# A change to a kernel

A Trainium2 kernel in Tile. Each change is traced through the code before it is run; then its result is given, and at the end why.

## The inputs

From the reference program:

~~~python
D_MODEL = 1024
BATCH = 1
SEQ = 2048
DEPTH = 2
GRID_W = 64
CTX_LEN = 256
D_CHUNK = D_MODEL // 4
D_ATTN = D_MODEL // 2
D_LRU = D_MODEL // 4
D_MIX = D_CHUNK + D_ATTN + D_LRU
CHUNK = 128
A_GROUPS = 4
A_GDIM = D_CHUNK // A_GROUPS
HEAD_DIM = 64
N_HEADS = D_ATTN // HEAD_DIM
N_KV_HEADS = N_HEADS // 4
GQA_GROUP = N_HEADS // N_KV_HEADS
D_KV = N_KV_HEADS * HEAD_DIM
Q_BLOCK = 128
ROPE_THETA = 10000.0
LRU_BLOCKS = 4
LRU_BDIM = D_LRU // LRU_BLOCKS
CONV_W = 4
LRU_C = 8.0
N_DIR = 2
IN_SPLITS = (D_CHUNK, D_CHUNK, D_CHUNK,
             D_ATTN, D_KV, D_KV, D_ATTN,
             D_LRU, D_LRU)
IN_OFFSETS = tuple(int(s) for s in np.cumsum(IN_SPLITS)[:-1])
D_IN = int(sum(IN_SPLITS))
ALPHA = (2.0 * DEPTH) ** 0.25
BETA = (8.0 * DEPTH) ** -0.25
LN_EPS = 1e-6
RMS_EPS = 1e-6
kernel_name = "hybrid_parallel_groups_dit_block"
_first_inputs = setup_inputs
_narrow_inputs = setup_inputs
~~~

The reference program's inputs, by name, type and shape:

~~~text
x: float32 [1, 2048, 1024]
c: float32 [1, 1024]
ctx: float32 [1, 256, 1024]
c_ctx: float32 [1024]
w_ada: float32 [2, 1024, 3072]
b_ada: float32 [2, 3072]
w_in: float32 [2, 1024, 2560]
a_norm_g: float32 [2, 256]
a_norm_b: float32 [2, 256]
a_ws: float32 [2, 4, 128, 128]
a_bs: float32 [2, 4, 128]
q_norm_g: float32 [2, 64]
k_norm_g: float32 [2, 64]
conv_w: float32 [2, 4, 256]
conv_b: float32 [2, 256]
lru_wr: float32 [2, 2, 4, 64, 64]
lru_br: float32 [2, 2, 256]
lru_wi: float32 [2, 2, 4, 64, 64]
lru_bi: float32 [2, 2, 256]
lru_lam: float32 [2, 2, 256]
w_o: float32 [2, 1024, 1024]
ln_g: float32 [2, 1024]
ln_b: float32 [2, 1024]
~~~

## The kernel

This version passes the check below. Parts that the changes do not touch are left out, as marked.

~~~python
import math
from contextlib import ExitStack
from types import SimpleNamespace
import concourse.bass as bass
import concourse.tile as tile
from concourse import mybir
from concourse._compat import with_exitstack
F32 = mybir.dt.float32
F16 = mybir.dt.float16
BF16 = mybir.dt.bfloat16
I32 = mybir.dt.int32
AF = mybir.ActivationFunctionType
OP = mybir.AluOpType
AX = mybir.AxisListType.X
PSUM = bass.MemoryType.PSUM
DRAM = bass.MemoryType.DRAM
D = 1024
KC = 8
SEQ = 2048
CTX = 256
TB = 256
NB = 1 + SEQ // TB
NKT = (CTX + SEQ) // 128
D_IN = 2560
ALPHA = (2.0 * 2) ** 0.25
LN_EPS = 1e-6
RMS_EPS = 1e-6
WS = 256.0
def rows_bcast(src, n, parts=128):
    return bass.AP(tensor=src.tensor, offset=src.offset, ap=[[0, parts], [1, n]])
class Router:
    def __init__(self, open_pool, groups):
        self.by = {}
        for i, tags in enumerate(groups):
            pool = open_pool(i)
            for t in tags.split():
                self.by[t] = pool
    def tile(self, shape, dtype, name, tag=None, bufs=None):
        kw = {} if bufs is None else {"bufs": bufs}
        return self.by[tag or name].tile(shape, dtype, name=name, tag=tag or name, **kw)
# ... lines 41 to 46 left out
):
    nc = tc.nc
    DEPTH = w_in.shape[0]
    V, S, G, T = nc.vector, nc.scalar, nc.gpsimd, nc.tensor
    cst = ctx.enter_context(tc.tile_pool(name="cst", bufs=1))
    dr = ctx.enter_context(tc.tile_pool(name="dr", bufs=1, space=DRAM))
    idF = cst.tile([128, 128], F32, name="idF")
    idH = cst.tile([128, 128], F16, name="idH")
    nhalf = cst.tile([128, 32], F32, name="nhalf")
    vcs = cst.tile([128, KC, 2], F32, name="vcs")
    adaT = [[cst.tile([128, KC, 2], F32, name=f"adaT{l}{j}") for j in range(2)] for l in range(DEPTH)]
    gate_d = [dr.tile([2, D], F32, name=f"gate_d{l}") for l in range(DEPTH)]
    x1_d = dr.tile([SEQ, D], F32, name="x1_d")
    c1_d = dr.tile([CTX, D], F32, name="c1_d")
    KK = cst.tile([128, 2, NKT, 128], F16, name="KK")
    KB = cst.tile([65, 2, NKT, 128], F16, name="KB")
    VX = cst.tile([128, NKT, 2, 130], F16, name="VX")
    MZ = [cst.tile([128, 2, 65], F16, name=f"MZ{i}") for i in range(3)]
    def rsq(pool, dst, src, scale, eps, n):
        t = pool.tile([128, n], F32, name="rsq_t", tag=f"rsq{n}", bufs=2)
        G.tensor_scalar(t, src, scale, eps, op0=OP.mult, op1=OP.add)
        G.tensor_tensor(dst, t, nhalf[:, :n], op=OP.pow)
    def consts_late():
        V.memset(nhalf, -0.5)
        V.tensor_copy(idH, idF)
        V.memset(VX[:, :, :, 128:129], 1.0)
        for m in MZ:
            V.memset(m, 0.0)
        G.memset(KB[64:65], 1.0)
    def ada_start():
        with tc.tile_pool(name="c0", bufs=1) as p, tc.tile_pool(name="c0p", bufs=1, space=PSUM) as pp:
            craw = p.tile([16, 128], F32, name="craw")
# ... lines 79 to 81 left out
            for j in range(2):
                for k in range(KC):
                    w = p.tile([128, 2, 512], F32, name=f"wada{j}{k}")
# ... lines 85 to 88 left out
            for j in range(2):
                bt = p.tile([2, D], F32, name=f"bt{j}")
                nc.scalar.dma_start(bt, rows_bcast(b_ada[0, j * D:(j + 1) * D], D, 2))
                bts.append(bt)
            iot = p.tile([128, 128], I32, name="iot")
# ... lines 94 to 96 left out
            cps = pp.tile([128, 2, KC], F32, name="cps")
            T.transpose(cps.rearrange("p i k -> p (i k)"), craw, idF[:16, :16])
            V.tensor_copy(vcs, cps.rearrange("p i k -> p k i"))
            for j in range(2):
                acc = pp.tile([2, 2, 512], F32, name=f"acc{j}")
# ... lines 102 to 104 left out
                row = p.tile([2, D], F32, name=f"row{j}")
                V.scalar_tensor_tensor(row, acc.rearrange("p a b -> p (a b)"), float(j), bts[j],
                                       op0=OP.add, op1=OP.add)
                tp = pp.tile([128, KC, 2], F32, name=f"tp{j}")
# ... lines 109 to 111 left out
    GRP = {"uv": (0, 512), "ag": (512, 512), "kv": (1024, 512), "bg": (1536, 512), "cc": (2048, 512)}
    def load_w(l, g, pool, stage):
        c0, w = GRP[g]
        wh = pool.tile([128, KC, w], F16, name=f"wh_{g}")
        wl = pool.tile([128, KC, w], F16, name=f"wl_{g}")
# ... lines 117 to 126 left out
    def open_ahead(l):
        def op(i):
            return wst.enter_context(tc.tile_pool(name=f"pre{l}_{i}", bufs=1, side="right", reuse_waits="tile"))
        pre[l] = Router(op, ["wh_cc wl_cc", "xhp xlp",
                             "gqk gsw ang anb lwh lwl wsh wsl pc sp t0 t1 t2 t3"][:3])
    def setup(l, stile, ptile, q):
# ... lines 133 to 140 left out
        gqk = K.gqk = pool.tile([128, 2, 64], F32, "gqk")
        q.dma_start(gqk[:, 0], rows_bcast(q_norm_g[l], 64))
        q.dma_start(gqk[:, 1], rows_bcast(k_norm_g[l], 64))
        K.ang = pool.tile([128, 256], F32, "ang")
        q.dma_start(K.ang, rows_bcast(a_norm_g[l], 256))
        K.anb = pool.tile([128, 256], F32, "anb")
# ... lines 147 to 153 left out
        pc = K.pc = pool.tile([128, 26], F32, "pc")
# ... lines 155 to 158 left out
        gsw = K.gsw = pool.tile([128, 2, 2, 2, 16], F32, "gsw")
# ... lines 160 to 163 left out
        sp = K.sp = pool.tile([128, 4], F32, "sp")
        t0, t1, t2, t3 = (pool.tile([128, 4], F32, f"t{i}") for i in range(4))
        S.activation(t0, pc[:, 0:4], AF.Abs)
        S.activation(t0, t0, AF.Exp, scale=-1.0)
        yield
        V.tensor_scalar(t1, t0, 2.0, None, op0=OP.add)
        V.reciprocal(t1, t1)
        V.tensor_tensor(t1, t1, t0, op=OP.mult)
        V.tensor_tensor(t2, t1, t1, op=OP.mult)
# ... lines 173 to 178 left out
        V.tensor_tensor(t3, t3, t1, op=OP.mult)
        V.tensor_scalar(t3, t3, 2.0, None, op0=OP.mult)
        V.tensor_scalar(t0, pc[:, 0:4], -1.0, 0.0, op0=OP.mult, op1=OP.max)
        V.tensor_tensor(t3, t3, t0, op=OP.add)
        V.tensor_scalar(sp, t3, 8.0, None, op0=OP.mult)
# ... lines 184 to 186 left out
        wsh = K.wsh = pool.tile([128, 4, 128], F16, "wsh")
        V.tensor_copy(wsh.rearrange("p g q -> p (g q)"), wsp)
        wsl = K.wsl = pool.tile([128, 4, 128], F16, "wsl")
        V.tensor_tensor(wsl.rearrange("p g q -> p (g q)"), wsp, wsh.rearrange("p g q -> p (g q)"),
                        op=OP.subtract)
        lwh = K.lwh = pool.tile([128, 2, 2, 2, 128], F16, "lwh")
        lwl = K.lwl = pool.tile([128, 2, 2, 2, 128], F16, "lwl")
# ... lines 194 to 206 left out
    def pump(gens, n):
        while n and gens:
            try:
                next(gens[0])
                n -= 1
            except StopIteration:
                gens.pop(0)
    def layer(l):
# ... lines 215 to 218 left out
        QSd = [dr.tile([128, 8, TB], F16, name=f"QSd{l}_{b}") for b in range(NB)]
        SBd = [dr.tile([128, 2, 512], F32, name=f"SBd{l}_{b}") for b in range(NB)]
        YAd = [dr.tile([128, 2, 2, TB], F16, name=f"YAd{l}_{b}") for b in range(NB)]
        YCd = [dr.tile([128, 2, 2, TB], F16, name=f"YCd{l}_{b}") for b in range(NB)]
        LRd = [dr.tile([4, 128, 2, TB], F32, name=f"LRd{l}_{b}") for b in range(NB)]
        full = lambda b: b > 0 or not last
        ysc = lambda b: 2.0 ** -4 if b else 2.0 ** -8
        lp = lctx.enter_context(tc.tile_pool(name=f"lp{l}", bufs=1))
        hbl = [None, None]
        hbc = lp.tile([128, 2], F32, name="hbc")
        def z_phase():
            st = ExitStack()
            def op(i):
                return st.enter_context(tc.tile_pool(name=f"z{l}_{i}", bufs=1, reuse_waits="tile"))
            def pop(i):
                return st.enter_context(tc.tile_pool(name=f"zps{l}_{i}", bufs=1, space=PSUM, reuse_waits="tile"))
# ... lines 235 to 238 left out
            K = SET[l]
# ... lines 240 to 242 left out
            def stage():
                t = stg[cnt[0] % len(stg)]
                cnt[0] += 1
                return zp.tile([128, 512], F32, name="wf", tag=t, bufs=dep.get(t, 1))
            order = ["cc", "ag", "kv", "uv", "bg"]
            def ada_gate():
                for h in range(2):
                    ps = pp.tile([2, 512], F32, name="gtp", tag="zps", bufs=4)
                    c0 = 2 * D + h * 512
                    for k in range(KC):
                        w = zp.tile([128, 512], F32, name="wga", tag="xm", bufs=2)
# ... lines 254 to 256 left out
                    bt = zp.tile([2, 512], F32, name="gbt", tag="sbg")
# ... lines 258 to 260 left out
            W = Wt[l]
            rxb = [None] * NB
            hfl = [None, None]
            def lru(b):
                n = TB
                rx = rxb[b]
                xr = zp.tile([128, 2, n], F32, name="xr", tag="xr")
# ... lines 268 to 274 left out
                xrh = zp.tile([128, 2, n], F16, name="xrh", tag="xrh")
                V.tensor_copy(xrh, xr)
                xrl = zp.tile([128, 2, n], F16, name="xrl", tag="xrl")
# ... lines 278 to 280 left out
                for d in range(2):
                    gt = []
                    for gi in range(2):
                        ps = pp.tile([128, 2, n], F32, name="gps", tag="zc", bufs=2)
                        g = zp.tile([128, 2, n], F32, name=f"gt{gi}", tag=f"gt{gi}", bufs=1 + gi)
# ... lines 286 to 299 left out
                    th = zp.tile([128, 2, n], F32, name="th", tag="th")
                    S.activation(th, r, AF.Tanh)
                    a = zp.tile([128, 2, n], F32, name="lra", tag="lra", bufs=2)
# ... lines 303 to 309 left out
                    if d == 0:
                        h = r
                        hc = zp.tile([128, 2], F32, name="hc", tag="hc", bufs=2)
# ... lines 313 to 332 left out
            IW = 1.0 / WS
            xT = {}
            side, sets, late = [], [], []
            def start(g):
                if next(g, 0) is None:
                    side.append(g)
            def tick():
                for g in list(side):
                    if next(g, 0) == 0:
                        side.remove(g)
            def prep(b):
                ci = 0 if b else 1
                src = x_src[(b - 1) * TB:b * TB] if b else c_src
                xh = zp.tile([128, KC, n], F16, name="xh", tag="xh", bufs=2)
                xl = zp.tile([128, KC, n], F16, name="xl", tag="xl", bufs=2)
                xn = {}
                def xload(h):
                    for t in range(2):
                        xt = zp.tile([128, 512], F32, name="xn", tag="xn", bufs=3)
                        nc.sync.dma_start(xt, src[t * 128:(t + 1) * 128, h * 512:(h + 1) * 512])
                        xn[t, h] = xt
# ... lines 354 to 356 left out
                for k2 in range(KC // 2):
# ... lines 358 to 360 left out
                    tr = pp.tile([128, 2, n], F32, name="tr", tag="tr", bufs=2)
                    xm = zp.tile([128, 2, n], F32, name="xm", tag="xm", bufs=2)
# ... lines 363 to 374 left out
            def nat(xT_b, t, g, c0=0):
                xh, xl = xT_b
                wh, wl = W[g]
                w = 512 - c0
                ps = pp.tile([128, 512], F32, name="zps", tag="zps", bufs=4)
                ts = slice(t * 128, (t + 1) * 128)
                for k in range(KC):
                    T.matmul(ps[:, :w], xh[:, k, ts], wh[:, k, c0:], start=(k == 0), stop=False)
                    T.matmul(ps[:, :w], xh[:, k, ts], wl[:, k, c0:], start=False, stop=False)
                    T.matmul(ps[:, :w], xl[:, k, ts], wh[:, k, c0:], start=False, stop=(k == KC - 1))
                return ps
            def gmlp(b, uv, sag):
                mv = zp.tile([128, 2, 2], F32, name="mv", tag="mv")
                for t in range(2):
                    s6 = zp.tile([128, 6], F32, name="s6", tag="s6", bufs=2)
                    V.bn_stats(s6, uv[:, t, 256:512])
                    V.bn_aggr(mv[:, t], s6)
                rv = zp.tile([128, 2], F32, name="rv", tag="rv")
# ... lines 393 to 399 left out
                vhl = zp.tile([128, 2, 2, 256], F16, name="vhl", tag="vhl")
# ... lines 401 to 406 left out
                ga = pp.tile([128, 4, 2, 64], F32, name="ga", tag="zps", bufs=4)
# ... lines 408 to 418 left out
                yt = pp.tile([128, 2, n], F32, name="yt", tag="tr", bufs=2)
# ... lines 420 to 422 left out
                ya = zp.tile([128, 2, 2, n], F16, name="ya", tag="vhl")
# ... lines 424 to 426 left out
            def heads(b, qk, ss):
                h0 = 0 if full(b) else 8
                nh = 10 - h0
                rs = zp.tile([128, 2, 10], F32, name="rs", tag="rs")
                rt = zp.tile([128, 2, 10], F32, name="rt", tag="rt")
# ... lines 432 to 434 left out
                if full(b):
                    QS = zp.tile([128, 8, n], F16, name="QS", tag="QS")
                kcs, qcs = [], []
                for t in range(2):
# ... lines 439 to 441 left out
                    t1 = zp.tile([128, 10, 64], F32, name="t1", tag="t1")
# ... lines 443 to 446 left out
                    else:
                        rp = zp.tile([128, 2, 64], F32, name="rp", tag="rp")
                        r0 = (b - 1) * TB + t * 128
                        nc.sync.dma_start(rp, rope[r0:r0 + 128])
                        ct = zp.tile([128, 2, 64], F32, name="ct", tag="ct")
                        G.tensor_tensor(ct, rp[:, 0:1].to_broadcast([128, 2, 64]), K.gqk, op=OP.mult)
                        sn = zp.tile([128, 2, 64], F32, name="sn", tag="sn")
                        G.tensor_tensor(sn, rp[:, 1:2].to_broadcast([128, 2, 64]),
                                        K.gsw.rearrange("p a h s f -> p a (h s f)"), op=OP.mult)
                        t2 = zp.tile([128, 10, 64], F32, name="t2", tag="t2")
# ... lines 457 to 467 left out
                    kc = zp.tile([128, 2, 3, 64], F16, name="kc", tag="kc", bufs=2)
# ... lines 469 to 471 left out
                    if full(b):
                        qc = zp.tile([128, 8, 2, 64], F16, name="qc", tag="qc", bufs=2)
# ... lines 474 to 478 left out
                for t in range(2):
# ... lines 480 to 483 left out
                    kp = pp.tile([128, 2, 2, 128], F16, name="kp", tag="tr", bufs=2)
# ... lines 485 to 489 left out
                    if full(b):
                        qp = pp.tile([128, 8, 128], F16, name="qp", tag="tr", bufs=2)
# ... lines 492 to 496 left out
            def block(b, bi):
# ... lines 498 to 500 left out
                rx = zp.tile([128, 2, n + 3], F32, name="rx", tag="rx", bufs=2)
                rxb[b] = rx
                sg = zp.tile([128, 2, n], F32, name="sg", tag="sbg")
                wh, wl = W["cc"]
                for cc in range(4 if full(b) else 2):
                    ps = pp.tile([128, n], F32, name="cps", tag="zc", bufs=2)
# ... lines 507 to 532 left out
                qk = [zp.tile([128, 10, 64], F32, name=f"qk{t}", tag="qk", bufs=2) for t in range(2)]
                ss = zp.tile([128, 2, 10], F32, name="ss", tag="ss")
                if full(b):
                    sag = zp.tile([128, 2, 256], F32, name="sag", tag="sag", bufs=2)
# ... lines 537 to 544 left out
                for t in range(2):
                    kt = 2 * b + t
                    c0 = 0 if full(b) else 256
                    ps = nat(xTb, t, "kv", c0)
                    o = 256 - c0
                    S.copy(qk[t][:, (4 if full(b) else 8):10].rearrange("p a b -> p (a b)"), ps[:, 0:o + 128])
                    pv = ps[:, o + 128:o + 256].rearrange("p (a b) -> p a b", b=64)
                    S.activation(VX[:, kt, :, 64:128], pv, AF.Copy, scale=IW)
                    V.scalar_tensor_tensor(VX[:, kt, :, 0:64], pv, IW, VX[:, kt, :, 64:128],
                                           op0=OP.mult, op1=OP.subtract)
                    sq = zp.tile([128, 10, 64], F32, name="sq", tag="t1")
                    S.activation(sq[:, h0:], qk[t][:, h0:], AF.Square)
                    V.tensor_reduce(ss[:, t, h0:], sq[:, h0:], axis=AX, op=OP.add)
                    tick()
                start(heads(b, qk, ss))
                if full(b):
                    uv = zp.tile([128, 2, 512], F32, name="uv", tag="uv")
                    for t in range(2):
                        ps = nat(xTb, t, "uv")
                        S.activation(uv[:, t], ps, AF.Gelu_apprx_tanh, scale=IW)
                        tick()
                    start(gmlp(b, uv, sag))
                    pump(late, 100)
                    for t in range(2):
                        sbg = zp.tile([128, 512], F32, name="sbg", tag="sbg")
                        ps = nat(xTb, t, "bg")
                        S.activation(sbg, ps, AF.Silu, scale=IW)
                        nc.sync.dma_start(SBd[b][:, t], sbg)
                        tick()
            border = list(range(NB)) if full(0) else [1, 0] + list(range(2, NB))
            with tc.manual_schedule(engines={nc.tensor.engine}):
                if border[0] in xpre:
                    xT[border[0]] = xpre.pop(border[0])
                else:
                    pump([prep(border[0])], 100)
                if l == 0:
                    pump([load_w(l, "cc", pre[l], stage)], 100)
                    sets.append(setup(l, lambda sh, dt, nm: zp.tile(sh, dt, nm, tag="xm", bufs=2),
                                      lambda sh, dt, nm: pp.tile(sh, dt, nm, tag="tr", bufs=2), nc.scalar))
# ... lines 584 to 589 left out
                else:
                    start(late[0])
                for bi, b in enumerate(border):
                    if l == 0 and bi == 1:
                        start(ada_gate())
                    block(b, bi)
                    while bi + 1 < NB and border[bi + 1] not in xT:
                        tick()
                while side:
                    tick()
            st.close()
        def att_phase():
            st = ExitStack()
            def op(i):
                return st.enter_context(tc.tile_pool(name=f"a{l}_{i}", bufs=1, reuse_waits="tile"))
            def pop(i):
                return st.enter_context(tc.tile_pool(name=f"aps{l}_{i}", bufs=1, space=PSUM, reuse_waits="tile"))
            p = Router(op, ["aQS aQB", "P Pl", "asb wad brow pxn pxm pm ol rc", "yB yt aya ayc", "OH OL",
                            "gB lng lnb r xw st6 amv arv anm rsq1"])
            pp = Router(pop, ["stp", "pv", "sps", "mm"])
            OH = p.tile([128, KC, D], F16, name="OH")
            OL = p.tile([128, KC, D], F16, name="OL")
            gB = p.tile([128, 2, D], F32, name="gB")
            lng = p.tile([128, D], F32, name="lng")
            lnb = p.tile([128, D], F32, name="lnb")
            PE, DV, PO = range(3)
            vt = [0.0, 0.0, 0.0]
            def use(e, cost):
                vt[e] = max(vt[e], vt[PE]) + cost
            def less_busy(cv, cg):
                v = max(vt[DV], vt[PE]) + cv <= max(vt[PO], vt[PE]) + cg
                use(DV if v else PO, cv if v else cg)
                return V if v else G
            def lru_back(p):
                items = [(b, cc) for b in ([0] if full(0) else []) + list(range(NB - 1, 0, -1)) for cc in range(2)]
                lrs = {}
                def ld(b, cc):
                    lr = lrs[b, cc] = p.tile([128, 4, TB], F32, name="lr", tag="lr", bufs=2)
                    na = 4 if b else 3
                    nc.sync.dma_start(lr[:, 0:na], LRd[b][0:na, :, cc].rearrange("a p t -> p a t"))
                ld(*items[0])
                for i, (b, cc) in enumerate(items):
                    if i + 1 < len(items):
                        ld(*items[i + 1])
                    yield
                    lr = lrs.pop((b, cc))
                    if b == 0:
                        hb = lr[:, 2]
                    else:
                        hb = p.tile([128, TB], F32, name="hb", tag=f"hb{cc}", bufs=2)
                        V.tensor_tensor_scan(hb[:, ::-1], lr[:, 2, ::-1], lr[:, 3, ::-1], hbl[cc],
                                             op0=OP.mult, op1=OP.add)
                        hbl[cc] = hb[:, 0:1]
                        use(DV, 0.35)
                    yield
                    G.tensor_tensor(lr[:, 0], lr[:, 0], hb, op=OP.add)
                    G.tensor_tensor(lr[:, 0], lr[:, 0], lr[:, 1], op=OP.mult)
                    use(PO, 1.4)
                    yield
                    yc = p.tile([128, 2, TB], F16, name="yc", tag="yc", bufs=2)
                    S.activation(yc[:, 0], lr[:, 0], AF.Copy, scale=ysc(b))
                    yield
                    V.scalar_tensor_tensor(yc[:, 1], lr[:, 0], ysc(b), yc[:, 0], op0=OP.mult, op1=OP.subtract)
                    use(DV, 0.33)
                    nc.sync.dma_start(YCd[b][:, :, cc], yc)
            def wo_prep():
                wfs = {}
                def ld(k):
                    wfs[k] = p.tile([128, D], F32, name="wof", tag="xw", bufs=2)
                    nc.sync.dma_start(wfs[k], w_o[l, k * 128:(k + 1) * 128])
                ld(0)
                ld(1)
                nc.sync.dma_start(gB[:, 0], rows_bcast(gate_d[l][0], D))
                if full(0):
                    nc.sync.dma_start(gB[:, 1], rows_bcast(gate_d[l][1], D))
                nc.sync.dma_start(lng, rows_bcast(ln_g[l], D))
                nc.sync.dma_start(lnb, rows_bcast(ln_b[l], D))
                for _ in range(3):
                    yield
                for k in range(KC):
                    S.activation(OH[:, k], wfs[k], AF.Copy, scale=WS)
                    yield
                    for q in range(2):
                        qs = slice(q * 512, (q + 1) * 512)
                        V.scalar_tensor_tensor(OL[:, k, qs], wfs[k][:, qs], WS, OH[:, k, qs],
                                               op0=OP.mult, op1=OP.subtract)
                        use(DV, 0.6)
                        yield
                    if k + 2 < KC:
                        ld(k + 2)
                G.tensor_scalar(gB[:, 0], gB[:, 0], 2.0 ** -4, 1.0, op0=OP.mult, op1=OP.mult)
                use(PO, 1.0)
            units = [(b, h) for b in range(1, NB) for h in range(8)]
            if full(0):
                first = [(0, h) for h in range(8)]
                m = len(units) - 8
                units = (units[:m + 4] + first[0:3] + units[m + 4:m + 5] + first[3:6] + units[m + 5:m + 6]
                         + first[6:8] + units[m + 6:])
            blk, sbs, yas = {}, {}, {}
            def load(b):
                QS = p.tile([128, 8, TB], F16, name="aQS", tag="aQS", bufs=2)
                nc.sync.dma_start(QS, QSd[b])
                QB = p.tile([65, 8, TB], F16, name="aQB", tag="aQB", bufs=2)
                nc.sync.dma_start(QB[0:64], QSd[b][0:64])
                blk[b] = (QS, QB)
            def load_sb(b):
                sb = p.tile([128, 2, 512], F32, name="asb", tag="asb", bufs=2)
                nc.sync.dma_start(sb, SBd[b])
                sbs[b] = sb
            def load_ya(b):
                ya = p.tile([128, 2, 2, TB], F16, name="aya", tag="aya", bufs=2)
                nc.sync.dma_start(ya, YAd[b])
                yc = p.tile([128, 2, 2, TB], F16, name="ayc", tag="ayc", bufs=2)
                nc.sync.dma_start(yc, YCd[b])
                yas[b] = (ya, yc)
            def maxp(u):
                b, h = units[u]
                if h == 0:
                    load(b)
                QS, QB = blk[b]
                kv = h // 4
                nk = CTX + SEQ if b else CTX
                mz = MZ[u % 3]
                for t in range(2):
                    pm = p.tile([128, 5], F32, name="pm", tag="pm", bufs=4)
                    i = 0
                    for k0 in range(0, nk, 512):
                        w = min(512, nk - k0)
                        ps = pp.tile([128, 512], F32, name="sps", tag="sps", bufs=3)
                        T.matmul(ps[:, :w], QS[:, h, t * 128:(t + 1) * 128],
                                 KK[:, kv].rearrange("p a b -> p (a b)")[:, k0:k0 + w], start=True, stop=True)
                        V.tensor_reduce(pm[:, i:i + 1], ps[:, :w], axis=AX, op=OP.max)
                        use(PE, w / 2370)
                        use(DV, 0.06 + w / 960)
                        i += 1
                        if i < 5 or t == 0:
                            yield
                    V.tensor_reduce(mz[:, t, 64:65], pm[:, :i], axis=AX, op=OP.max, negate=True)
                    use(DV, 0.08)
                for _ in range(5):
                    yield
                mp = pp.tile([65, TB], F32, name="mp", tag="sps", bufs=3)
                for t in range(2):
                    T.matmul(mp[:, t * 128:(t + 1) * 128], mz[:, t], idH, start=True, stop=True)
                S.copy(QB[64:65, h], mp[64:65])
            def ada_pe(l2):
                for j in (1, 0, 2):
                    for h in range(2):
                        c0 = j * D + h * 512
                        acc = pp.tile([2, 512], F32, name="acc", tag="mm", bufs=1)
                        brow = p.tile([128, 512], F32, name="brow", tag="brow")[0:2]
                        nc.sync.dma_start(brow, rows_bcast(b_ada[l2, c0:c0 + 512], 512, 2))
                        ws = {}
                        def ld(k):
                            ws[k] = p.tile([128, 512], F32, name="wad", tag="wad", bufs=3)
                            nc.sync.dma_start(ws[k], w_ada[l2, k * 128:(k + 1) * 128, c0:c0 + 512])
                        for k in range(3):
                            ld(k)
                        yield
                        yield
                        for k in range(KC):
                            T.matmul(acc, vcs[:, k], ws[k], start=(k == 0), stop=(k == KC - 1))
                            use(PE, 0.86)
                            if k + 3 < KC:
                                ld(k + 3)
                            yield
                        V.scalar_tensor_tensor(brow, acc, float(j == 1), brow, op0=OP.add, op1=OP.add)
                        use(DV, 0.6)
                        if j == 2:
                            nc.sync.dma_start(gate_d[l2][:, h * 512:(h + 1) * 512], brow)
                            yield
                            continue
                        yield
                        yield
                        tp = pp.tile([128, 4, 2], F32, name="atp", tag="sps", bufs=3)
                        for k in range(4):
                            T.transpose(tp[:, k], brow[:, k * 128:(k + 1) * 128], idF[:2, :2])
                        V.tensor_copy(adaT[l2][j][:, 4 * h:4 * h + 4], tp)
            def prep_ahead(l2, b, pool):
                xh = pool.tile([128, KC, TB], F16, name="xhp")
                xl = pool.tile([128, KC, TB], F16, name="xlp")
                for t in range(2):
                    ts = slice(t * 128, (t + 1) * 128)
                    xt = p.tile([128, D], F32, name="pxn", tag="pxn")
                    r0 = (b - 1) * TB + t * 128
                    nc.sync.dma_start(xt, x1_d[r0:r0 + 128])
                    for _ in range(4):
                        yield
                    for q in range(2):
                        tr = pp.tile([128, 4, 128], F32, name="ptr", tag="sps", bufs=3)
                        xm = p.tile([128, 4, 128], F32, name="pxm", tag="pxm")
# ... lines 781 to 783 left out
                        for i in range(4):
                            k = 4 * q + i
                            S.activation(xm[:, i], tr[:, i], AF.Identity, bias=adaT[l2][0][:, k, 0:1],
                                         scale=adaT[l2][1][:, k, 0:1])
                        yield
                        ks = slice(4 * q, 4 * q + 4)
                        G.tensor_scalar(xh[:, ks, ts], xm, 1.0, 1.0, op0=OP.mult, op1=OP.mult)
                        use(PO, 0.5)
                        yield
                        V.tensor_tensor(xl[:, ks, ts], xm, xh[:, ks, ts], op=OP.subtract)
                        use(DV, 0.6)
                        yield
                xpre[b] = (xh, xl)
            def load_w_ahead(l2, g, pool):
                c0, w = GRP[g]
                wh = pool.tile([128, KC, w], F16, name=f"wh_{g}")
                wl = pool.tile([128, KC, w], F16, name=f"wl_{g}")
                Wt[l2][g] = (wh, wl)
                ws = {}
                def ld(k):
                    ws[k] = p.tile([128, 512], F32, name="wfp", tag="wad", bufs=3)
                    nc.sync.dma_start(ws[k], w_in[l2, k * 128:(k + 1) * 128, c0:c0 + w])
                ld(0)
                ld(1)
                for k in range(KC):
# ... lines 809 to 811 left out
                    yield
                    S.activation(wh[:, k], ws[k], AF.Copy, scale=WS)
                    yield
                    V.scalar_tensor_tensor(wl[:, k], ws[k], WS, wh[:, k], op0=OP.mult, op1=OP.subtract)
                    use(DV, 0.6)
            yBs, pvs, pls, exps = {}, {}, {}, []
            wos, lnq, outs, done = [], [], [], set()
            tail = [0]
            def scores(u, j):
                b, h = units[u]
                QS, QB = blk[b]
                kv = h // 4
                if j == 0 and h == 0:
                    load_sb(b)
                if j == 0 and h == 7:
                    load_ya(b)
                ps = pp.tile([128, 2, TB], F32, name="stp", tag="stp", bufs=2)
                for i in range(2):
                    kt = 2 * j + i
                    T.matmul(ps[:, i], KK[:, kv, kt], QS[:, h], start=True, stop=False)
                    T.matmul(ps[:, i], KB[:, kv, kt], QB[:, h], start=False, stop=True)
                use(PE, 0.44)
                P = p.tile([128, 2, TB], F32, name="P", tag="P", bufs=PB)
                S.activation(P, ps, AF.Exp)
                exps.append((u, j, P))
            def low():
                u, j, P = exps.pop(0)
                Ph = P.bitcast(BF16).rearrange("p i (t c) -> p i t c", c=2)[:, :, :, 1]
                Pl = p.tile([128, 2, TB], F16, name="Pl", tag="Pl", bufs=PB - 1)
                less_busy(0.6, 1.23).tensor_tensor(Pl, P, Ph, op=OP.subtract)
                pls[u, j] = (Ph, Pl)
            def attend(u, j):
                b, h = units[u]
                kv = h // 4
                npr = NKT // 2 if b else 1
                if j == 0:
                    pvs[u] = pp.tile([128, 2, 130], F32, name="pv", tag="pv", bufs=2)
                pv = pvs[u]
                Ph, Pl = pls.pop((u, j))
                for i in range(2):
                    kt = 2 * j + i
                    for t in range(2):
                        ts = slice(t * 128, (t + 1) * 128)
                        first = j == 0 and i == 0 and t == 0
                        end = j == npr - 1 and i == 1 and t == 1
                        T.matmul(pv[:, t, 0:129], Ph[:, i, ts], VX[:, kt, kv, 0:129], start=first,
                                 stop=False, skip_group_check=True)
                        T.matmul(pv[:, t, 64:129], Pl[:, i, ts], VX[:, kt, kv, 64:129], start=False,
                                 stop=end, skip_group_check=True)
                use(PE, 0.35)
                if j == npr - 1:
                    outs.append(head_out(u))
            def head_out(u):
                b, h = units[u]
                pv = pvs.pop(u)
                ol = p.tile([128, 2, 64], F32, name="ol", tag="ol", bufs=2)
                S.copy(ol, pv[:, :, 0:64])
                yield
                sb = sbs[b]
                if h == 0:
                    yBs[b] = p.tile([128, 2, 512], F32, name="yB", tag="yB", bufs=2)
                yB = yBs[b]
                rc = p.tile([128, 2], F32, name="rc", tag="rc", bufs=2)
                V.reciprocal(rc, pv[:, :, 128])
                V.tensor_tensor(ol, ol, pv[:, :, 64:128], op=OP.add)
                for t in range(2):
                    hs = slice(h * 64, (h + 1) * 64)
                    V.scalar_tensor_tensor(yB[:, t, hs], ol[:, t], rc[:, t:t + 1], sb[:, t, hs],
                                           op0=OP.mult, op1=OP.mult)
                use(DV, 0.7)
                if h == 7:
                    wos.append(wo(b))
            def wo(b):
                yB = yBs.pop(b)
                blk.pop(b)
                sbs.pop(b)
                ya, yc = yas.pop(b)
                ci = 0 if b else 1
                src = x_src[(b - 1) * TB:b * TB] if b else c_src
                dst = x_dst[(b - 1) * TB:b * TB] if b else c1_d
                yt = p.tile([128, 2, 4, TB], F16, name="yt", tag="yt", bufs=1)
                def ptile(shape, name):
                    if not tail[0]:
                        return pp.tile(shape, F32, name=name, tag="mm", bufs=1)
                    tail[0] += 1
                    return pp.tile(shape, F32, name=name, tag="sps", bufs=3)
                xts = []
                for t in range(2):
                    xt = p.tile([128, D], F32, name="xt", tag="xw", bufs=2)
# ... lines 901 to 904 left out
                for c2 in range(2):
                    ps = ptile([128, 2, TB], "ytp")
                    for i in range(2):
                        for t in range(2):
                            cc = 2 * c2 + i
                            T.transpose(ps[:, i, t * 128:(t + 1) * 128], yB[:, t, cc * 128:(cc + 1) * 128], idF)
                    use(PE, 0.44)
                    cs = slice(2 * c2, 2 * c2 + 2)
                    S.activation(yt[:, 0, cs], ps, AF.Copy, scale=ysc(b))
                    yield
                    V.scalar_tensor_tensor(yt[:, 1, cs], ps, ysc(b), yt[:, 0, cs], op0=OP.mult, op1=OP.subtract)
                    use(DV, 0.6)
                    yield
                    yield
                def chunk(hl, k, ts):
                    if k < 2:
                        return ya[:, hl, k, ts]
                    if k < 6:
                        return yt[:, hl, k - 2, ts]
                    return yc[:, hl, k - 6, ts]
                for t in range(2):
                    ts = slice(t * 128, (t + 1) * 128)
                    xt = xts[t]
                    r = p.tile([128, D], F32, name="r", tag="r", bufs=2)
                    st6 = p.tile([128, 2, 6], F32, name="st6", tag="st6", bufs=2)
                    for nh in range(2):
                        ns = slice(nh * 512, (nh + 1) * 512)
                        ps = ptile([128, 512], "wops")
                        for k in (0, 1, 6, 7, 2, 3, 4, 5):
                            T.matmul(ps, chunk(0, k, ts), OH[:, k, ns], start=(k == 0), stop=False)
                            T.matmul(ps, chunk(0, k, ts), OL[:, k, ns], start=False, stop=False)
                            T.matmul(ps, chunk(1, k, ts), OH[:, k, ns], start=False, stop=(k == 5))
                            use(PE, 0.65)
                            yield
                        V.tensor_tensor(r[:, ns], ps, gB[:, ci, ns], op=OP.mult)
                        V.scalar_tensor_tensor(r[:, ns], xt[:, ns], ALPHA, r[:, ns], op0=OP.mult, op1=OP.add)
                        use(DV, 1.2)
                        yield
                        V.bn_stats(st6[:, nh], r[:, ns])
                        use(DV, 0.6)
                        yield
                    lnq.append(affine(b, t, r, st6, dst[ts]))
            def affine(b, t, r, st6, dst):
                mv = p.tile([128, 2], F32, name="amv", tag="amv", bufs=2)
                V.bn_aggr(mv, st6)
                use(DV, 0.1)
                yield
                rv = p.tile([128, 1], F32, name="arv", tag="arv", bufs=2)
                rsq(p, rv, mv[:, 1:2], 1.0, LN_EPS, 1)
                use(PO, 0.7)
                yield
                yield
                nm = p.tile([128, 1], F32, name="anm", tag="anm", bufs=2)
                V.tensor_scalar(nm, mv[:, 0:1], rv, -1.0, op0=OP.mult, op1=OP.mult)
                use(DV, 0.13)
                yield
                for q in range(4):
                    qs = slice(q * 256, (q + 1) * 256)
                    S.activation(r[:, qs], r[:, qs], AF.Identity, bias=nm, scale=rv)
                    yield
                    e = less_busy(0.4, 0.79)
                    e.tensor_tensor(r[:, qs], r[:, qs], lng[:, qs], op=OP.mult)
                    yield
                    e = less_busy(0.4, 0.79)
                    e.tensor_tensor(r[:, qs], r[:, qs], lnb[:, qs], op=OP.add)
                    yield
                nc.sync.dma_start(dst, r)
                if t:
                    done.add(b)
            LAG = 3
            PB = 5
            steps = [(u, j) for u, (b, h) in enumerate(units) for j in range(NKT // 2 if b else 1)]
            mx = [maxp(u) for u in range(len(units))]
            def upto(u):
                while len(units) - len(mx) <= u and mx:
                    try:
                        next(mx[0])
                    except StopIteration:
                        mx.pop(0)
            class Rate:
                def __init__(self, rate):
                    self.rate, self.due = rate, 0.0
                def __call__(self, gens):
                    self.due += self.rate
                    n = int(self.due)
                    self.due -= n
                    pump(gens, n)
            begin, need = {}, {}
            for s, (u, j) in enumerate(steps):
                begin.setdefault(u, s)
            total = 0
            for u, (b, h) in enumerate(units):
                total += 14 if b else 7
                need[u] = total + 1
            pumped, due = need[1], 0.0
            def pace(s):
                nonlocal pumped, due
                u0 = steps[s][0]
                rate = 0.0
                for u in range(u0 + 1, min(u0 + 5, len(units))):
                    rate = max(rate, (need[u] - pumped) / max(begin[u] - 2 - s, 1))
                due += rate
                n = int(due)
                due -= n
                pumped += n
                pump(mx, n)
            rights = ExitStack()
            lrp = rights.enter_context(tc.tile_pool(name=f"lr{l}", bufs=1, side="right", reuse_waits="tile"))
            def ahead():
                rights.close()
                if last:
                    return
                while adas or 1 not in done:
                    yield
                open_ahead(l + 1)
                for g in (prep_ahead(l + 1, 1, pre[l + 1]), load_w_ahead(l + 1, "cc", pre[l + 1]),
                          setup(l + 1, lambda sh, dt, nm: p.tile(sh, dt, nm, tag="wad", bufs=3),
                                lambda sh, dt, nm: pp.tile(sh, dt, nm, tag="sps", bufs=3), nc.sync)):
                    for a in g:
                        yield
            backs, preps, later = [lru_back(lrp)], [wo_prep()], [ahead()]
            adas = [] if last else [ada_pe(l + 1)]
            rwo, rln, rback, rprep, rlater = (Rate(x) for x in (0.8, 0.5, 1.6, 0.6, 0.6))
            with tc.manual_schedule(engines={nc.tensor.engine, nc.vector.engine, nc.scalar.engine,
                                             nc.gpsimd.engine}):
                upto(1)
                for s in range(len(steps) + LAG):
                    if s < len(steps):
                        u, j = steps[s]
                        if j == 0:
                            upto(u)
                        scores(u, j)
                        pace(s)
                    for g in list(outs):
                        pump([g], 1)
                    outs[:] = [g for g in outs if g.gi_frame is not None]
                    if len(exps) > 1 or s >= len(steps):
                        if exps:
                            low()
                    if s >= LAG:
                        attend(*steps[s - LAG])
                    rwo(wos)
                    rln(lnq)
                    if adas:
                        pump(adas, 1)
                        if s == 70:
                            pump(adas, 1000)
                    rback(backs)
                    rprep(preps)
                    if s == 60:
                        pump(backs, 1000)
                        pump(preps, 1000)
                    if s > 60:
                        rlater(later)
                pump(outs, 100)
                pump(later, 10000)
                tail[0] = 1
                while wos or lnq:
                    pump(wos, 1)
                    pump(lnq, 1)
            st.close()
        z_phase()
# ... lines 1067 to 1069 left out
    SET = [SimpleNamespace() for _ in range(DEPTH)]
# ... lines 1071 to 1078 left out
_INS = ['x', 'c', 'ctx', 'c_ctx', 'w_ada', 'b_ada', 'w_in', 'a_norm_g', 'a_norm_b', 'a_ws', 'a_bs',
        'q_norm_g', 'k_norm_g', 'conv_w', 'conv_b', 'lru_wr', 'lru_br', 'lru_wi', 'lru_bi', 'lru_lam',
        'w_o', 'ln_g', 'ln_b']
_OUTS = [((1, 2048, 1024), 'float32')]
def rope_table(n=SEQ, grid_w=64, theta=10000.0, nf=16):
    import numpy as np
    pos = np.arange(n)
    inv = np.power(np.float32(theta), -np.arange(nf, dtype=np.float32) / np.float32(nf)).astype(np.float32)
    tab = np.zeros((n, 2, 2, 2, nf), np.float32)
    for half, idx in enumerate((pos // grid_w, pos % grid_w)):
        ang = idx.astype(np.float32)[:, None] * inv
        co, si = np.cos(ang), np.sin(ang)
        tab[:, 0, half, 0], tab[:, 0, half, 1] = co, co
        tab[:, 1, half, 0], tab[:, 1, half, 1] = -si, si
    return tab.reshape(n, 2, 64)
def kernel(**inputs):
# ... lines 1095 to 1101 left out
    for name in _INS + ["rope"]:
        a = rope_table() if name == "rope" else _np.ascontiguousarray(inputs[name])
        arrays[f"in_{name}_dram"] = a
        args.append(nc.dram_tensor(f"in_{name}_dram", a.shape, _mybir.dt.from_np(a.dtype), kind="ExternalInput").ap())
    for i, (shape, dtype) in enumerate(_OUTS):
        dt = _mybir.dt.from_np(_np.dtype(dtype))
        args.append(nc.dram_tensor(f"out_{i}_dram", shape, dt, kind="ExternalOutput").ap())
# ... lines 1109 to 1113 left out
~~~

## The check

Each version is built for the chip and then run in the instruction-level simulator with its race detector on. The run must end, and the outputs must be finite and agree with the reference within bounds. A version can fail by a data race, a semaphore race, a deadlock, NaN or inf, wrong values, a read of memory that it has not written, or a refusal by the build. The simulator fills memory that was never written with NaN and refuses most reads of bytes that still belong to an earlier tile. Tile gives a tile its slot at its first write; tiles of one tag take their slots in the order in which the code first writes them, while other ready work may be reordered; a deadlock over slots is found when the kernel is built. The race detector takes semaphore waits and drains, with what follows from them, as order. Queue order serves between TensorE's matmuls and transposes, except in the row-tile case below; on another engine it does not order a compute instruction's write after an earlier compute instruction's read, whatever the distance. It also counts as data races, when nothing orders them, two engines on one PSUM bank and 32-partition quadrant, reads included; two matmuls from different row tiles of one tiling mode into one bank and quadrant; and two Pool instructions in which different Q7 cores both read or both write the same 16 partitions, the cores being counted from each operand's start partition. A wait on an engine's compute instruction covers its earlier compute instructions. Most reads of SBUF or PSUM bytes last written under another tensor's name are refused, padding included.

## Change 1, to the kernel above

~~~diff
--- before.py
+++ after.py
@@ -624,34 +624,43 @@
                 items = [(b, cc) for b in ([0] if full(0) else []) + list(range(NB - 1, 0, -1)) for cc in range(2)]
                 lrs = {}
                 def ld(b, cc):
-                    lr = lrs[b, cc] = p.tile([128, 4, TB], F32, name="lr", tag="lr", bufs=2)
+                    lr = lrs[b, cc] = p.tile([128, 4, TB], F32, name="lr", tag="lr", bufs=3)
                     na = 4 if b else 3
                     nc.sync.dma_start(lr[:, 0:na], LRd[b][0:na, :, cc].rearrange("a p t -> p a t"))
                 ld(*items[0])
-                for i, (b, cc) in enumerate(items):
-                    if i + 1 < len(items):
+                n, hbs, ycs = len(items), {}, {}
+                for i in range(n + 3):
+                    if i + 1 < n:
                         ld(*items[i + 1])
-                    yield
-                    lr = lrs.pop((b, cc))
-                    if b == 0:
-                        hb = lr[:, 2]
-                    else:
-                        hb = p.tile([128, TB], F32, name="hb", tag=f"hb{cc}", bufs=2)
-                        V.tensor_tensor_scan(hb[:, ::-1], lr[:, 2, ::-1], lr[:, 3, ::-1], hbl[cc],
-                                             op0=OP.mult, op1=OP.add)
-                        hbl[cc] = hb[:, 0:1]
-                        use(DV, 0.35)
-                    yield
-                    G.tensor_tensor(lr[:, 0], lr[:, 0], hb, op=OP.add)
-                    G.tensor_tensor(lr[:, 0], lr[:, 0], lr[:, 1], op=OP.mult)
-                    use(PO, 1.4)
-                    yield
-                    yc = p.tile([128, 2, TB], F16, name="yc", tag="yc", bufs=2)
-                    S.activation(yc[:, 0], lr[:, 0], AF.Copy, scale=ysc(b))
-                    yield
-                    V.scalar_tensor_tensor(yc[:, 1], lr[:, 0], ysc(b), yc[:, 0], op0=OP.mult, op1=OP.subtract)
-                    use(DV, 0.33)
-                    nc.sync.dma_start(YCd[b][:, :, cc], yc)
+                    if 0 <= i - 3:
+                        b, cc = items[i - 3]
+                        hb, yc = hbs.pop((b, cc)), ycs.pop((b, cc))
+                        V.scalar_tensor_tensor(yc[:, 1], hb, ysc(b), yc[:, 0], op0=OP.mult, op1=OP.subtract)
+                        use(DV, 0.33)
+                        nc.sync.dma_start(YCd[b][:, :, cc], yc)
+                    if 0 <= i - 2 < n:
+                        b, cc = items[i - 2]
+                        yc = ycs[b, cc] = p.tile([128, 2, TB], F16, name="yc", tag="yc", bufs=2)
+                        S.activation(yc[:, 0], hbs[b, cc], AF.Copy, scale=ysc(b))
+                    if 0 <= i - 1 < n:
+                        b, cc = items[i - 1]
+                        lr, hb = lrs.pop((b, cc)), hbs[b, cc]
+                        G.tensor_tensor(hb, lr[:, 0], hb if b else lr[:, 2], op=OP.add)
+                        G.tensor_tensor(hb, hb, lr[:, 1], op=OP.mult)
+                        use(PO, 1.4)
+                    if i < n:
+                        b, cc = items[i]
+                        lr = lrs[b, cc]
+                        hb = hbs[b, cc] = p.tile([128, TB], F32, name="hb", tag="hb", bufs=4)
+                        if b:
+                            V.tensor_tensor_scan(hb[:, ::-1], lr[:, 2, ::-1], lr[:, 3, ::-1], hbl[cc],
+                                                 op0=OP.mult, op1=OP.add)
+                            if b > 1:
+                                hc = p.tile([128, 1], F32, name="hbk", tag=f"hbk{cc}", bufs=2)
+                                V.tensor_copy(hc, hb[:, 0:1])
+                                hbl[cc] = hc
+                            use(DV, 0.4)
+                    yield
             def wo_prep():
                 wfs = {}
                 def ld(k):
@@ -681,10 +690,7 @@
                 use(PO, 1.0)
             units = [(b, h) for b in range(1, NB) for h in range(8)]
             if full(0):
-                first = [(0, h) for h in range(8)]
-                m = len(units) - 8
-                units = (units[:m + 4] + first[0:3] + units[m + 4:m + 5] + first[3:6] + units[m + 5:m + 6]
-                         + first[6:8] + units[m + 6:])
+                units = [(0, h) for h in range(8)] + units
             blk, sbs, yas = {}, {}, {}
             def load(b):
                 QS = p.tile([128, 8, TB], F16, name="aQS", tag="aQS", bufs=2)
@@ -823,7 +829,7 @@
                 kv = h // 4
                 if j == 0 and h == 0:
                     load_sb(b)
-                if j == 0 and h == 7:
+                if j == (6 if b else 0) and h == 7:
                     load_ya(b)
                 ps = pp.tile([128, 2, TB], F32, name="stp", tag="stp", bufs=2)
                 for i in range(2):
@@ -972,6 +978,7 @@
                 if t:
                     done.add(b)
             LAG = 3
+            s0 = 8 if full(0) else 0
             PB = 5
             steps = [(u, j) for u, (b, h) in enumerate(units) for j in range(NKT // 2 if b else 1)]
             mx = [maxp(u) for u in range(len(units))]
@@ -996,7 +1003,7 @@
             for u, (b, h) in enumerate(units):
                 total += 14 if b else 7
                 need[u] = total + 1
-            pumped, due = need[1], 0.0
+            pumped, due = need[0], 0.0
             def pace(s):
                 nonlocal pumped, due
                 u0 = steps[s][0]
@@ -1024,10 +1031,10 @@
                         yield
             backs, preps, later = [lru_back(lrp)], [wo_prep()], [ahead()]
             adas = [] if last else [ada_pe(l + 1)]
-            rwo, rln, rback, rprep, rlater = (Rate(x) for x in (0.8, 0.5, 1.6, 0.6, 0.6))
+            rwo, rln, rback, rprep, rlater = (Rate(x) for x in (0.8, 0.5, 0.33, 0.45, 0.6))
             with tc.manual_schedule(engines={nc.tensor.engine, nc.vector.engine, nc.scalar.engine,
                                              nc.gpsimd.engine}):
-                upto(1)
+                upto(0)
                 for s in range(len(steps) + LAG):
                     if s < len(steps):
                         u, j = steps[s]
@@ -1043,18 +1050,19 @@
                             low()
                     if s >= LAG:
                         attend(*steps[s - LAG])
-                    rwo(wos)
+                    if not preps:
+                        rwo(wos)
                     rln(lnq)
                     if adas:
                         pump(adas, 1)
-                        if s == 70:
+                        if s == 70 + s0:
                             pump(adas, 1000)
                     rback(backs)
                     rprep(preps)
-                    if s == 60:
+                    if s == 66 + s0:
                         pump(backs, 1000)
                         pump(preps, 1000)
-                    if s > 60:
+                    if s > 66 + s0:
                         rlater(later)
                 pump(outs, 100)
                 pump(later, 10000)
~~~

### Trace

1. The diff, hunk by hunk.
 - `lru_back`: tag `lr` goes from 2 to 3 buffers. Tags `hb0` and `hb1` become one `hb` with 4. `hbk0`/`hbk1` (2 each) carry the scan state. The body becomes a four-stage pipeline over `i in range(n + 3)`, with one yield per trip.
 - `units`: context block 0 moves from near the end to the front.
 - `scores`: `load_ya` moves to j == 6 for b > 0 and stays at j == 0 for b == 0.
 - `s0 = 8` is added where `full(0)`.
 - `pumped = need[0]`, and `upto(0)` replaces `upto(1)`.
 - Rates: `rback` 1.6 to 0.33, `rprep` 0.6 to 0.45.
 - Loop: `rwo` runs only once `preps` is empty. Forced completions move to `66 + s0`, and to `70 + s0` for `adas`.

2. Slots of `lr`. Trip i loads item i+1, G reads item i-1, V scans item i. With 3 slots, item i+1 takes the slot of item i-2, whose last reader was traced in trip i-1 (`G.tensor_tensor(hb, hb, lr[:, 1], ...)`). At i=0, items 0 and 1 are loaded. At i=2, item 3 takes slot 0 after item 0 was consumed in trip 1. On the last trips `i + 1 < n` stops the loads. No cycle.

3. Slots of `hb` and `yc`. Item i takes the slot of item i-4, last read by the V subtract at trip i-1 as item (i-1)-3. For b == 0 there is no scan, so is the first-write order kept? Item 0 is first written by G in trip 1, and that stage stands before stage i of trip 1. Item 1 is written by G in trip 2, before the scan of item 2. Order kept. `yc` for item i-2 reuses item i-4's slot, stored in trip i-1.

4. Scan carry. G now overwrites `hb` in place, so could the next scan read a changed state? `V.tensor_copy(hc, hb[:, 0:1])` is traced before that G write, and the next scan reads `hc`. For b == 8 the scan reads `hbl[cc]` as before; its setter is in left-out lines. At b == 1 nothing reads a further carry. A new `hbk` reuses the slot two back, whose scan is already traced. Operands are fp32 SBUF and legal for V and G.

5. Space. `lrp` goes from 8+4+2 = 14 KiB to 12+4+2 = 18 KiB plus four tiny tiles. `rights.close()` still precedes `open_ahead(l + 1)`, whose `wh_cc wl_cc xhp xlp` alone take 24 KiB in that same region. The larger peak was there already.

6. `units` in layer 0: steps 0 to 7 are (0, h), each with j=0 only; block 1 starts at s=8. `aQS`: block 0 is loaded in `maxp(0)`, block 1 in `maxp(8)`, and block 2 reuses block 0's slot long after the scores of s=7. `upto(u)` before `scores(u, j)` still ensures that `QB[64:65, h]` is written.

7. `load_ya(b)` reads `YAd[b]` and `YCd[b]`. Who writes `YCd[b]` first? The printed writer is `nc.sync.dma_start(YCd[b][:, :, cc], yc)` in `lru_back`. For b=1 in layer 0, unit 15 with j=6 is s = 8 + 63 + 6 = 77, after `pump(backs, 1000)` at s = 74. In layer 1 the load is at s = 69, after 66. Both close.

8. The same question for b=0 in layer 0. Unit 7 has h == 7 and j == 0, so `load_ya(0)` is traced inside `scores` at s = 7. `rback(backs)` stands after `scores`, so it has been called for s = 0..6. Its due value runs 0.33, 0.66, 0.99, 1.32 (one pump at s=3), 0.65, 0.98, 1.31 (second at s=6). Only trips i=0 and i=1 of `lru_back` have been traced.
 - The store of item 0, (0,0), sits under `if 0 <= i - 3`, so it is in trip 3, the fourth pump: 0.33 × 13 = 4.29, at s = 12.
 - Item 1, (0,1), is in trip 4, the fifth pump, at s = 15.
 - The load `nc.sync.dma_start(yc, YCd[b])` for b=0 at s = 7 therefore precedes both writes in the traced program.

9. Could something else order or supply those bytes? Tile derives dependencies from trace order, so the later store becomes a write after the read, not a producer for it. The manual schedule changes nothing there. `YCd{l}_0` is a fresh DRAM tile per layer. `lru_back` still builds block 0's result from `LRd[0]`, with `lr[:, 2]` as the backward part, so no printed z-phase line fills it. `wo(0)` starts late, but it uses `yas[0]`, filled by the early load; delaying `rwo` does not reload it. In the passing version block 0 came after unit 50 or so, with `backs` complete at s == 60. The unwritten data is what `chunk(hl, 6, ts)` and `c1_d` would use.

10. The `rwo` gate. `wo_prep` has 3 + 8·3 = 27 yields and ends on pump 28; 0.45 × 63 = 28.35, so at s = 62. `rwo` then runs from s = 63 and its first pump is at s = 64. `wo(0)` writes `ytp` in tag `mm`, bufs=1. `ada_pe` also holds `acc` in `mm`: four groups of 12 yields and two of 11, 70 in all. The last group's matmuls are segments 62 to 69 and its V read is segment 70, at s = 69. A transpose into `mm` traced between s = 64 and s = 69 would wait for `acc` to be released, while later matmuls of `acc` stand behind it in the manual PE order. That is a slot cycle.

11. Whether `ytp` falls in that window depends on any yields in the left-out lines 901 to 904. With up to four, its first transpose is at s = 69 or earlier, and `rwo` runs before `pump(adas, 1)` there. With more, it falls after. The deadlock is possible, not settled by printed lines.

12. Other places. `yB` for block 2 comes at about s = 80 and reuses block 0's slot, read by `wo(0)`'s transposes; with `rwo` live since s = 63 these are traced earlier unless many yields are hidden. `gB[:, 1]` and `OH`/`OL` are complete before `wo(0)`, since `rwo` waits for `preps`. `rights.close()` runs at the first `rlater`, after `backs` is exhausted.

13. Weighing. Two faults stand out: the load of `YCd[0]` at s = 7, before its stores at s = 12 and s = 15, and a possible `mm` slot cycle at s = 64 to 69. The first follows from printed lines on every schedule; the second rests on unseen yields, though the build would report it ahead of simulation. The forecast is a read of memory never written, with the deadlock as the main alternative.

Verdict before the run: it reads memory that it has not written, or goes out of bounds (chance of passing: 4 in 100).

### Result

The version deadlocked.

~~~text
DeadlockException: Deadlock detected!
Tile aya_10165 (needed by I-10166, InstDMACopy from kernel.py::707) is waiting for a slot of tag 'aya' (without tag= or offset=, a tile's tag is its name) of pool 'a0_3' (bufs=2); all of that tag's slots are held by aya_6338, aya_8368.
Tile aQS_9970 (needed by I-9971, InstDMACopy from kernel.py::697) is waiting for a slot of tag 'aQS' (without tag= or offset=, a tile's tag is its name) of pool 'a0_0' (bufs=2); all of that tag's slots are held by aQS_6211, aQS_8171.
Tile aQB_9972 (needed by I-9973, InstDMACopy from kernel.py::699) is waiting for a slot of tag 'aQB' (without tag= or offset=, a tile's tag is its name) of pool 'a0_0' (bufs=2); all of that tag's slots are held by aQB_6213, aQB_8173.
Tile asb_10245 (needed by I-10246, InstDMACopy from kernel.py::703) is waiting for a slot of tag 'asb' (without tag= or offset=, a tile's tag is its name) of pool 'a0_2' (bufs=2); all of that tag's slots are held by asb_6371, asb_8443.
Tile xt_9557 (needed by I-9558, InstDMACopy from kernel.py::907) is waiting for a slot of tag 'xw' of pool 'a0_5' (bufs=2); all of that tag's slots are held by xt_8057, xt_8059.
Tile ayc_10167 (needed by I-10168, InstDMACopy from kernel.py::709) is waiting for a slot of tag 'ayc' (without tag= or offset=, a tile's tag is its name) of pool 'a0_3' (bufs=2); all of that tag's slots are held by ayc_6340, ayc_8370.
Tile wfp_13080 (needed by I-13081, InstDMACopy from kernel.py::811) is waiting for a slot of tag 'wad' of pool 'a0_2' (bufs=3); all of that tag's slots are held by wad_8029, wad_8062, wad_8092.
Tile ytp_8116 (needed by I-8117, InstMatmult from kernel.py::916) is waiting for a slot of tag 'mm' of pool 'aps0_3' (bufs=1); all of that tag's slots are held by acc_7914.
If the tiles on a line above must be live at the same time, raise bufs= for their tag or give some of them another tag.
  line 1117, in kernel: with _tile.TileContext(nc) as tc:
~~~

## Trying a fix

Step 10 found it: `ytp_8116` waits on `mm`, held by `acc_7914`, whose later matmuls follow. `rwo` must also await `adas`. Steps 8 and 9's early `load_ya(0)` moves into `wo`. Back-to-back `wo` bodies also outrun `rln`: two 16-yield `affine` bodies take 64 steps at 0.5.

~~~diff
--- before.py
+++ after.py
@@ -830,5 +830,5 @@
                 if j == 0 and h == 0:
                     load_sb(b)
-                if j == (6 if b else 0) and h == 7:
+                if j == 6 and h == 7:
                     load_ya(b)
                 ps = pp.tile([128, 2, TB], F32, name="stp", tag="stp", bufs=2)
@@ -892,4 +892,6 @@
                 blk.pop(b)
                 sbs.pop(b)
+                if not b:
+                    load_ya(b)
                 ya, yc = yas.pop(b)
                 ci = 0 if b else 1
@@ -1032,5 +1034,5 @@
             backs, preps, later = [lru_back(lrp)], [wo_prep()], [ahead()]
             adas = [] if last else [ada_pe(l + 1)]
-            rwo, rln, rback, rprep, rlater = (Rate(x) for x in (0.8, 0.5, 0.33, 0.45, 0.6))
+            rwo, rln, rback, rprep, rlater = (Rate(x) for x in (0.8, 0.6, 0.33, 0.45, 0.6))
             with tc.manual_schedule(engines={nc.tensor.engine, nc.vector.engine, nc.scalar.engine,
                                              nc.gpsimd.engine}):
@@ -1051,5 +1053,5 @@
                     if s >= LAG:
                         attend(*steps[s - LAG])
-                    if not preps:
+                    if not preps and not adas:
                         rwo(wos)
                     rln(lnq)
~~~

`adas` empties at s = 70, so `ytp` comes after the last read of `acc`. `load_ya(0)` then follows the stores of s = 12 and 15. `wo(0)` starts about 8 steps later; its transposes still precede the `yB` of block 2 at s = 93. At 0.6, two `affine` bodies take about 54 steps, likely under one `wo` body, so `r` slots keep up. Left-out yields and space remain the risk. Chance of passing: 82 in 100.

The patched version passed the check.

The pass bears out the slot cycle; it was not run on a chip. The gate cures it, giving up the overlap of `wo(0)` with the end of `ada_pe`; by the same reasoning, finishing `adas` before s = 64 would also serve, which was not run. No run tested the gate, the moved load or the 0.6 rate alone. "Back-to-back `wo` bodies also outrun `rln`" guesses at lines 901 to 904: 46 printed yields at 0.8 take 57.5 steps, but six more would exceed 64.

## Why change 1 failed

Under `manual_schedule` TensorE keeps its traced order, so a tile's first write there must not wait for a slot whose release needs a TensorE instruction traced later. With `bufs=1`, that bars the first transpose into `ytp` while the `acc` tile in `mm` still has matmuls to be traced. Before the change, block 1's `wo` was appended only after `attend` at s = 74, past `pump(adas, 1000)` at s = 70.

On a chip. The build stops while the instructions are being ordered, so no program exists and nothing reaches a chip.

The trace in hindsight. Step 10 had the cycle and its counts right, but its window should end at s = 68: the last matmul of `acc` is traced there, so a transpose at s = 69 has none behind it and waits only for V's read. Step 13 went wrong: it set a possible build-time cycle below a fault that needs a built program. Pumps of `rwo` fall at s = 64, 65, 66, 67 and 69, so zero to three extra yields all put the first transpose ahead of the last `acc` matmul. Only four or more would escape this cycle, and that width deserved far more weight. Step 11 places the transpose rightly for four extra yields, at s = 69, but that case does not close the cycle. Step 12 puts `yB` of block 2 at about s = 80, which is where its scores begin; the tile is first written in `head_out` of its first head, at s = 93. Its `rights.close()` runs at the second call of `rlater`, since a rate of 0.6 pumps nothing on the first. Step 9's "after unit 50 or so" should read after 60 units.

Steps 8 and 9 describe a second fault in the printed trace order, whose outcome was not run. The patched version lacks it: `load_ya(0)` now stands in `wo(0)`, whose body first runs past s = 70.

The trace also left the pace of `lnq` unexamined. Once block 0 queues ahead of block 1, the first `wo` bodies follow each other instead of starting 72 steps apart, and the two buffers of `r` depend on `affine` keeping up.

To carry over. When a change lets one generator start earlier under a manual TensorE order, lay its first write to each tile on TensorE against the steps in which other tiles hold all slots of that tag and their release still needs TensorE instructions to be traced. Where such a cycle closes, the build reports it before any fault that needs the program to exist.
